# A change to a kernel

A Trainium2 kernel in Tile. Each change is traced through the code before it is run; then its result is given, and at the end why.

## The inputs

From the reference program:

~~~python
D_MODEL = 1024
BATCH = 1
SEQ = 512
DEPTH = 1
MLA_HEADS = 8
MLA_Q_RANK = 384
MLA_KV_RANK = 256
MLA_NOPE = 64
MLA_ROPE = 32
MLA_V = 64
ROPE_BASE = 10000.0
DIFF_HEADS = 4
DIFF_D = 64
IN_SPLITS = (MLA_Q_RANK, MLA_KV_RANK, MLA_ROPE,
             2 * DIFF_HEADS * DIFF_D, 2 * DIFF_HEADS * DIFF_D, DIFF_HEADS * 2 * DIFF_D)
IN_WIDTH = sum(IN_SPLITS)
IN_OFFSETS = tuple(int(v) for v in np.cumsum(IN_SPLITS)[:-1])
REL_BUCKETS = 32
REL_MAX_DIST = 128
MEM_LEN = 256
MEM_HEADS = 4
MEM_HEAD_DIM = D_MODEL // MEM_HEADS
D_FF = 2816
Q_BLOCK = 128
ALPHA = (2.0 * DEPTH) ** 0.25
BETA = (8.0 * DEPTH) ** -0.25
LN_EPS = 1e-5
RMS_EPS = 1e-6
kernel_name = "hybrid_mla_diffattn_macaron_deepnorm"
~~~

The reference program's inputs, by name, type and shape:

~~~text
x: float32 [1, 512, 1024]
mem: float32 [1, 256, 1024]
rel_bias: float32 [32, 8]
ffn1_w1: float32 [1, 1024, 2816]
ffn1_w3: float32 [1, 1024, 2816]
ffn1_w2: float32 [1, 2816, 1024]
ln1_g: float32 [1, 1024]
ln1_b: float32 [1, 1024]
w_in: float32 [1, 1024, 2208]
q_norm_g: float32 [1, 384]
kv_norm_g: float32 [1, 256]
w_q_b: float32 [1, 384, 768]
w_kv_b: float32 [1, 256, 1024]
lam_q1: float32 [1, 64]
lam_k1: float32 [1, 64]
lam_q2: float32 [1, 64]
lam_k2: float32 [1, 64]
diff_norm_g: float32 [1, 128]
w_gate: float32 [1, 1024, 2048]
b_gate: float32 [1, 2048]
w_up_mla: float32 [1, 512, 1024]
w_up_diff: float32 [1, 512, 1024]
w_o: float32 [1, 1024, 1024]
ln2_g: float32 [1, 1024]
ln2_b: float32 [1, 1024]
mem_w_q: float32 [1, 1024, 1024]
mem_w_kv: float32 [1, 1024, 2048]
mem_w_o: float32 [1, 1024, 1024]
ln3_g: float32 [1, 1024]
ln3_b: float32 [1, 1024]
ffn2_w1: float32 [1, 1024, 2816]
ffn2_w3: float32 [1, 1024, 2816]
ffn2_w2: float32 [1, 2816, 1024]
ln4_g: float32 [1, 1024]
ln4_b: float32 [1, 1024]
~~~

## The kernel

This version passes the check below. Parts that the changes do not touch are left out, as marked.

~~~python
import math
from contextlib import ExitStack, contextmanager
import numpy as np
import concourse.bass as bass
import concourse.tile as tile
from concourse import mybir
from concourse._compat import with_exitstack
F32 = mybir.dt.float32
F32R = mybir.dt.float32r
AF = mybir.ActivationFunctionType
ALU = mybir.AluOpType
AX = mybir.AxisListType
PSUM = bass.MemoryType.PSUM
DRAM = bass.MemoryType.DRAM
P = 128
D = 1024
S = 512
NT = S // P
KT = D // P
FF = 2816
NF = FF // P
ALPHA = 2.0 ** 0.25
LN_EPS = 1e-5
RMS_EPS = 1e-6
LAM_INIT = 0.8 - 0.6 * math.exp(0.0)
MLA_SCALE = 96.0 ** -0.5
DIFF_SCALE = 64.0 ** -0.5
MEM_SCALE = 256.0 ** -0.5
NEG = -1e30
REL = 640
SWAP = [(i + 16) % 32 for i in range(32)]
def f32(ap):
    return ap.bitcast(F32)
HOP, SOONER, LATER = 150.0, -2000.0, 4000.0
EARLY = 4
class Op:
    def __init__(self, forms, outs, ins):
        self.forms, self.end = forms, None
        self.reads, self.writes = ({x.tensor.name for x in aps} for aps in (ins, outs))
class Mark:
    def __init__(self):
        self.floor, self.ops = math.inf, ()
    @property
    def at(self):
        return max([self.floor] + [math.inf if op.end is None else op.end + HOP for op in self.ops])
class Issue:
    def __init__(self):
        self.clock, self.fibers, self.count = 0.0, [], 0
        self.free, self.ready, self.pending, self.delay, self.partly = {}, {}, [], 0.0, set()
    def pe(self, call, out, *ins):
        for op in self.conflicts(Op((), [out], ins)):
            self.hurry(op)
        call()
        self.clock = max([self.clock] + [self.ready.get(x.tensor.name, 0.0) + HOP for x in ins if x.tensor.name not in self.partly])
        self.clock += max(math.prod(out.shape[1:]) / 2.4 + 2.5, 107.0)
        self.ready[out.tensor.name] = self.clock + 60.0
    def push(self, forms, outs, ins):
        op = Op(forms, outs, ins)
        op.deps, op.delay = set(self.conflicts(op)), self.delay
        self.pending.append(op)
    def conflicts(self, op):
        return [p for p in self.pending if p.writes & (op.reads | op.writes) or p.reads & op.writes]
    def data(self, op):
        return max([0.0] + [self.ready.get(n, 0.0) + HOP for n in op.reads | op.writes])
    def best(self, op):
        data = self.data(op)
        return min(((max(self.free.get(e, 0.0), data), e, ns, lag, call) for e, ns, lag, call in op.forms), key=lambda f: f[0] + f[2])
    def leave(self, op):
        start, engine, ns, lag, call = self.best(op)
        call()
        self.free[engine] = start + ns
        op.end = start + ns + lag
        for n in op.writes:
            self.ready[n] = op.end
        self.pending.remove(op)
        for p in self.pending:
            p.deps.discard(op)
    def hurry(self, op):
        for p in [p for p in self.pending if p in op.deps]:
            self.hurry(p)
        if op.end is None:
            self.leave(op)
    def first(self):
        free = [(self.best(op)[0], self.data(op) + op.delay, i) for i, op in enumerate(self.pending) if not op.deps]
        start = min(free, default=(math.inf,))[0]
        return min(((due, i, s) for s, due, i in free if s <= start + 100.0), default=(0, None, math.inf))[:0:-1]
    @contextmanager
    def delayed(self, ns):
        self.delay, old = ns, self.delay
        yield
        self.delay = old
    def set(self, mark, *aps):
        names = {x.tensor.name for x in aps}
        mark.ops = [op for op in self.pending if op.writes & names]
        mark.floor = max([self.clock] + [self.ready.get(n, 0.0) + HOP for n in names])
        return mark
    def when(self, *aps):
        return self.set(Mark(), *aps)
    def spawn(self, gen, rank=1, wait=None):
        self.count += 1
        self.fibers.append([rank, self.count, gen, wait])
    def run(self):
        def at(f):
            return 0.0 if f[3] is None else f[3].at if isinstance(f[3], Mark) else 0.0 if f[3]() else math.inf
        while self.fibers or self.pending:
            start, i = self.first()
            if start <= self.clock:
                self.leave(self.pending[i])
                continue
            ready = [f for f in self.fibers if at(f) <= self.clock]
            if not ready:
                self.clock = min([start] + [at(f) for f in self.fibers])
                assert self.clock < math.inf, "every generator waits"
                continue
            f = min(ready, key=lambda f: f[:2])
            try:
                f[3] = next(f[2])
            except StopIteration:
                self.fibers.remove(f)
def form(engine, name, op, args, kw):
    outs = [kw[k] for k in ("out", "accum_out") if kw.get(k) is not None]
    if "out" not in kw:
        outs.append(args[0])
    ins = [x for x in (*args, *kw.values()) if isinstance(x, bass.AP) and not any(x is o for o in outs)]
    n = max(math.prod(x.shape[1:]) for x in outs + ins)
    if name == "scalar":
        ns = 55.0 + n / 1.2 + 93.0 * (len(ins) + len(outs) - 2)
    elif name == "vector":
        fast = sum(math.prod(x.shape[1:]) == n for x in ins) < 2 and not any(x.space == PSUM for x in ins)
        ns = 65.0 + n * (0.55 if fast else 1.04) + 63.0 * sum(math.prod(x.shape[1:]) == 1 for x in ins) * (n > 1)
    else:
        ns = 50.0 if name == "sync" else 120.0 + 80.0 * n
    return (name, ns, 1500.0 if name == "sync" else 0.0, lambda: getattr(engine, op)(*args, **kw)), outs, ins
class Timed:
    def __init__(self, issue, engine, name):
        self.issue, self.engine, self.name = issue, engine, name
    def __getattr__(self, op):
        def call(*args, **kw):
            f, outs, ins = form(self.engine, self.name, op, args, kw)
            self.issue.push([f], outs, ins)
        return call
@with_exitstack
def layer(ctx: ExitStack, tc: tile.TileContext, a: dict, out: bass.AP):
    nc = tc.nc
    const = ctx.enter_context(tc.tile_pool(name="const", bufs=1))
    wraw = ctx.enter_context(tc.tile_pool(name="wraw", bufs=3))
    wsplit = ctx.enter_context(tc.tile_pool(name="wsplit", bufs=5))
    arena = ctx.enter_context(tc.tile_pool(name="arena", bufs=20))
    ppool = ctx.enter_context(tc.tile_pool(name="ppool", bufs=2))
    work = ctx.enter_context(tc.tile_pool(name="work", bufs=7))
    tiny = [ctx.enter_context(tc.tile_pool(name=f"tiny{i}", bufs=n)) for i, n in enumerate((12, 6))]
    psum = ctx.enter_context(tc.tile_pool(name="psum", bufs=8, space=PSUM))
    dram = ctx.enter_context(tc.tile_pool(name="dram", bufs=1, space=DRAM))
    issue = Issue()
    act, dve, pool, sp = (Timed(issue, getattr(nc, e), e) for e in ("scalar", "vector", "gpsimd", "sync"))
    def slot(name, dtype=F32R, shape=None):
        return arena.tile(shape or [P, 2, 512], dtype, tag="slot", name=name)
    banks = {}
    def bank(name):
        for n, ops in list(banks.items()):
            if ops is not None and all(op.end is not None for op in ops):
                del banks[n]
        while len(banks) >= 8:
            n, ops = next((n, ops) for n, ops in banks.items() if ops is not None)
            for op in ops:
                issue.hurry(op)
            del banks[n]
        ps = psum.tile([P, 512], F32, tag="bank", name=name)
        banks[ps.tensor.name] = None
        return ps
    def drop(*tiles):
        for ps in tiles:
            n = ps.tensor.name
            banks[n] = [op for op in issue.pending if n in op.reads]
    def wk(name, dtype=F32):
        return work.tile([P, 512], dtype, tag="wk", name=name)
    def vec(name, n=1):
        return tiny[n > 1].tile([P, n], F32, tag=f"vec{n}", name=name)
    def scaled(out, src, scale=None):
        if scale is None:
            pair = [("scalar", "copy", (out, src), {}), ("vector", "tensor_copy", (out, src), {})]
        else:
            pair = [("scalar", "activation", (out, src, AF.Copy), {"scale": scale}),
                    ("vector", "tensor_scalar", (out, src, scale, None), {"op0": ALU.mult})]
        forms = [form(getattr(nc, e), e, *rest) for e, *rest in pair]
        issue.push([f[0] for f in forms], *forms[0][1:])
    def split(hi, lo, src, scale=None):
        scaled(hi, src, scale)
        if scale is None:
            dve.tensor_tensor(lo, src, f32(hi), op=ALU.subtract)
        else:
            dve.scalar_tensor_tensor(lo, src, scale, f32(hi), op0=ALU.mult, op1=ALU.subtract)
    def matmul(ps, w, x, start, stop, again=False):
        issue.pe(lambda: nc.tensor.matmul(ps, w, x, start=start, stop=stop, skip_group_check=again), ps, w, x)
    def mm3(ps, w, x, first, last, again=False):
        matmul(ps, w[0], x[0], first, False, again)
        matmul(ps, w[0], x[1], False, False, again)
        matmul(ps, w[1], x[0], False, last, again)
    def transpose(ps, src):
        issue.pe(lambda: nc.tensor.transpose(ps, src, ident), ps, src, ident)
    def hl_of(t, *ix):
        return [t[(slice(None), i) + ix] for i in (0, 1)]
    class Weights:
        def __init__(self, depth):
            self.specs, self.tiles, self.held, self.depth = [], {}, 0, depth
        def plan(self, key, src):
            self.specs.append((key, src))
        def fetch(self):
            key, src = self.specs.pop(0)
            if callable(src):
                hl = wsplit.tile([P, 2, 1024], F32R, tag="hl", name=f"{key}_hl")
                with issue.delayed(LATER):
                    src(hl)
                self.tiles[key] = hl
                self.held += 1
                return
            n = src.shape[1]
            raw = wraw.tile([P, 1024], F32, tag="raw", name=f"{key}_raw")
            sp.dma_start(raw[:, :n], src)
            hl = wsplit.tile([P, 2, 1024], F32R, tag="hl", name=f"{key}_hl")
            with issue.delayed(LATER):
                split(hl[:, 0, :n], hl[:, 1, :n], raw[:, :n])
            self.tiles[key] = hl
            self.held += 1
        def fill(self):
            while self.specs and self.held < self.depth:
                self.fetch()
        def take(self, key):
            while key not in self.tiles:
                self.fetch()
            return self.tiles[key]
        def done(self, key):
            del self.tiles[key]
            self.held -= 1
            self.fill()
    W = Weights(5)
    WA = Weights(3)
    ident = const.tile([P, P], F32, name="ident")
    small = const.tile([P, 22], F32, name="small")
    b_gate, g_q, g_kv, g_diff = small[:, 0:16], small[:, 16:19], small[:, 19:21], small[:, 21:22]
    half_b = const.tile([P, 16], F32, name="half_b")
    mhalf = const.tile([P, 4], F32, name="mhalf")
    mask = const.tile([P, S], F32, name="mask")
    hT = [const.tile([P, 4, 2, S], F32R, name=f"hT{i}") for i in range(2)]
    def consts():
        sp.dma_start(ident, a["ident"])
        sp.dma_start(small, a["small"])
        sp.dma_start(mask, a["mask"])
        nc.gpsimd.memset(mhalf, -0.5)
        dve.tensor_scalar(half_b, b_gate, 0.5, None, op0=ALU.mult)
    issue.partly |= {t.tensor.name for t in hT}
    def hk(k, toks=slice(None)):
        return [hT[k // 4][:, k % 4, i, toks] for i in (0, 1)]
    h_raw = []
    def first_loads():
        w = wraw.tile([P, 1024], F32, tag="raw", name="w1_raw")
        hl = wsplit.tile([P, 2, 1024], F32R, tag="hl", name="w1_hl")
        xT = a["xT"].rearrange("(k p) t -> p k t", p=P)
        for k0, k1, x0, x1 in ((0, 2, 0, 1), (2, 4, 1, 2), (4, 8, 2, 4), (8, 8, 4, 6), (8, 8, 6, 8)):
            if k1 > k0:
                c = slice(k0 * P, k1 * P)
                sp.dma_start(w[:, c], a["ffn1_w1"][0][:, c])
            if x0 % 2 == 0:
                h_raw.append(slot(f"xT{x0}", F32))
            raw = h_raw[-1][:, x0 % 2:x0 % 2 + x1 - x0]
            sp.dma_start(raw, xT[:, x0:x1])
            if k1 > k0:
                split(hl[:, 0, c], hl[:, 1, c], w[:, c])
            for k in range(x0, x1):
                split(hT[k // 4][:, k % 4, 0], hT[k // 4][:, k % 4, 1], raw[:, k - x0])
        W.specs.pop(0)
        W.tiles["w1_1_0"] = hl
        W.held = 1
    def project(name, w, toks=slice(None), o=0):
        ps = bank(name)
        for k in range(KT):
            mm3(ps, hl_of(w, slice(o + k * P, o + (k + 1) * P)), hk(k, toks), k == 0, k == KT - 1)
            if k % 2 and k < KT - 1:
                yield
        return ps
    def project_halves(keys, ready):
        ps = [bank(f"p{key}") for key in keys]
        for half in range(2):
            yield ready[2 * half]
            yield ready[2 * half + 1]
            toks = slice(256 * half, 256 * half + 256)
            for j, key in enumerate(keys):
                w = W.take(key)
                for k in range(KT):
                    mm3(ps[j][:, toks], hl_of(w, slice(k * P, (k + 1) * P)), hk(k, toks), k == 0, k == KT - 1)
                    if k % 4 == 3:
                        yield
                if half:
                    W.done(key)
        return ps
    h_dram = [dram.tile([S, D], F32, name=f"h_dram{i}") for i in range(3)]
    h_ready = {(n, t): Mark() for n in range(1, 4) for t in range(NT)}
    class Norm:
        def __init__(self, n):
            self.n = n
            self.g = slot(f"lng{n}", F32, [P, D])
            self.b = slot(f"lnb{n}", F32, [P, D])
            sp.dma_start(self.g, a[f"ln{n}_g"].partition_broadcast(P))
            sp.dma_start(self.b, a[f"ln{n}_b"].partition_broadcast(P))
        def __call__(self, t, acc, sums):
            n = self.n
            issue.delay = SOONER
            nmu = vec(f"nmu{n}_{t}")
            dve.tensor_scalar(nmu, sums[:, 0:1], sums[:, 1:2], -1.0 / D, op0=ALU.add, op1=ALU.mult)
            u = slot(f"u{n}_{t}", F32, [P, D])
            sq = slot(f"sq{n}_{t}", F32, [P, D])
            ssq = vec(f"ssq{n}_{t}")
            act.activation(sq, acc, AF.Square, bias=nmu, accum_out=ssq)
            dve.scalar_tensor_tensor(u, acc, nmu, self.g, op0=ALU.add, op1=ALU.mult)
            rstd = rsqrt_mean(ssq, D, LN_EPS, f"ln{n}_{t}")
            for c in [slice(0, 512), slice(512, D)] if n == 4 else [slice(0, D)]:
                dve.scalar_tensor_tensor(acc[:, c], u[:, c], rstd, self.b[:, c], op0=ALU.mult, op1=ALU.add)
                if n == 4:
                    sp.dma_start(out[t * P:(t + 1) * P, c], acc[:, c])
            issue.delay = 0.0
            if n < 4:
                issue.spawn(self.turn(t, acc), 0, issue.when(acc))
        def turn(self, t, acc):
            n = self.n
            for half in range(2):
                ps = bank(f"trh{n}_{t}_{half}")
                for k in range(4):
                    transpose(ps[:, k * P:(k + 1) * P], acc[:, (4 * half + k) * P:(4 * half + k + 1) * P])
                dst = hT[half][:, :, :, t * P:(t + 1) * P]
                split(dst[:, :, 0], dst[:, :, 1], ps.rearrange("p (k t) -> p k t", k=4))
                if n == 3:
                    for j in range(2):
                        act.copy(h_raw[2 * half + j][:, :, t * P:(t + 1) * P], ps[:, j * 256:(j + 1) * 256].rearrange("p (k t) -> p k t", k=2))
                drop(ps)
            sp.dma_start(h_dram[n - 1][t * P:(t + 1) * P], acc)
            issue.set(h_ready[n, t], *hT)
            yield
    def rsqrt_mean(ssq, n, eps, name, w=1):
        ms = vec(f"ms_{name}", w)
        dve.tensor_scalar(ms, ssq, 1.0 / n, eps, op0=ALU.mult, op1=ALU.add)
        rs = vec(f"rs_{name}", w)
        pool.tensor_tensor(rs, ms, mhalf[:, :w], op=ALU.pow)
        return rs
    class Residual:
        def __init__(self, n, src):
            self.n, self.src, self.acc = n, src, None
        def load(self):
            self.acc = [slot(f"acc{self.n}_{t}", F32, [P, D]) for t in range(NT)]
            for t in range(NT):
                sp.dma_start(self.acc[t], self.src[t * P:(t + 1) * P])
        def add(self, lhs, keys, first, last):
            n = self.n
            if self.acc is None:
                self.load()
            if last:
                norm = Norm(n)
            rhs = [W.take(key) for key in keys]
            m = len(keys)
            for t in range(NT):
                sums = vec(f"sums{n}_{t}", 2) if last else None
                for c in range(2):
                    ps = bank(f"res{n}_{keys[0]}_{t}_{c}")
                    for i in range(m):
                        mm3(ps, lhs(i, t), hl_of(rhs[i], slice(c * 512, c * 512 + 512)), i == 0, i == m - 1)
                    if t == NT - 1 and c == 1:
                        for key in keys:
                            W.done(key)
                    dst = self.acc[t][:, c * 512:(c + 1) * 512]
                    if first:
                        dve.scalar_tensor_tensor(dst, dst, ALPHA, ps, op0=ALU.mult, op1=ALU.add)
                    elif not last:
                        dve.tensor_tensor(dst, dst, ps, op=ALU.add)
                    else:
                        dve.scalar_tensor_tensor(dst, dst, 1.0, ps, op0=ALU.mult, op1=ALU.add, accum_out=sums[:, c:c + 1])
                    drop(ps)
                    if last and c == 1:
                        norm(t, self.acc[t], sums)
                    yield
    groups = [range(2 * g, 2 * g + 2) for g in range(9)] + [range(18, NF)]
    class Pair:
        def __init__(self, name, src, after=None):
            self.name, self.src, self.after, self.b = name, src, after, {}
        def load(self, *blocks):
            for i in blocks:
                if i not in self.b:
                    self.b[i] = slot(f"{self.name}_b{i}", F32, [P, 1024])
                    for w, src in enumerate(self.src):
                        sp.dma_start(self.b[i][:, w * 512:w * 512 + 512], src[i % 2][:, i // 2 * 512:i // 2 * 512 + 512])
        def plan(self):
            for i in ORDER:
                W.plan(f"{self.name}_{i}", lambda hl, i=i: self.make(i, hl))
        def make(self, i, hl):
            b = self.b
            if i == 1:
                self.load(0, 1, 3, 2)
            if self.after and i in (3, 2):
                self.after.load(*((0, 1) if i == 3 else (3, 2)))
            for at, other in {5: ((0, 1),), 6: ((0, 3),), 7: ((1, 3),), 4: ((0, 2),)}.get(i, ()):
                SUM.tensor_tensor(b[at], b[at], b[other], op=ALU.add)
            src = b[{1: 0, 5: 0, 6: 0, 4: 0, 3: 3, 7: 1, 2: 2}[i]]
            split(hl[:, 0], hl[:, 1], src)
            if i == 4:
                b.clear()
    ORDER = (1, 5, 6, 3, 7, 2, 4)
    SUM = dve
    def sums_of_h(n, sums):
        pts = [ppool.tile([P, 2, 13, P], F32R, tag="pt", name=f"S{n}_{i}").rearrange("p a b c -> p (a b c)") for i in range(2)]
        views = [t[:, :3072].rearrange("p (k i t) -> p k i t", k=6, i=2) for t in pts]
        s3 = [slot(f"S3_{n}_{i}") .rearrange("p k (i t) -> p k i t", i=2) for i in range(2)]
        sums[5] = lambda k: [views[0][:, k, i] for i in (0, 1)]
        sums[6] = lambda k: [views[1][:, k, i] for i in (0, 1)]
        sums[3] = lambda k: [views[k // 2][:, 4 + k % 2, i] for i in (0, 1)]
        sums[7] = lambda k: [s3[k // 2][:, k % 2, i] for i in (0, 1)]
        one, two = slice(0, 256), slice(256, 512)
        with issue.delayed(LATER):
            for j in range(2):
                up, low = h_raw[j], h_raw[2 + j]
                kk = slice(2 * j, 2 * j + 2)
                a, b, c = [wk(f"S{n}_{j}{i}").rearrange("p (k t) -> p k t", k=2) for i in "abc"]
                dve.tensor_tensor(a, low[:, :, two], up[:, :, two], op=ALU.subtract)
                split(views[0][:, kk, 0], views[0][:, kk, 1], a)
                dve.scalar_tensor_tensor(b, a, -1.0, up[:, :, one], op0=ALU.mult, op1=ALU.subtract)
                split(views[1][:, kk, 0], views[1][:, kk, 1], b)
                dve.scalar_tensor_tensor(c, b, -1.0, low[:, :, one], op0=ALU.mult, op1=ALU.subtract)
                split(views[j][:, 4:6, 0], views[j][:, 4:6, 1], c)
                dve.tensor_tensor(a, up[:, :, one], up[:, :, two], op=ALU.subtract)
                split(s3[j][:, :, 0], s3[j][:, :, 1], a)
        mark = issue.when(views[0], views[1], s3[0], s3[1])
        h_raw.clear()
        for i, (k0, toks) in {1: (0, one), 2: (4, one), 4: (4, two)}.items():
            sums[i] = lambda k, k0=k0, toks=toks: hk(k0 + k, toks)
        return mark
    def plan_ffn(n, w1, w3, w2):
        for f in groups[0]:
            W.plan(f"w1_{n}_{f}", w1[f])
            W.plan(f"w3_{n}_{f}", w3[f])
        pairs = [Pair(f"wp{n}_{p}", [w[2 * p:2 * p + 2] for w in (w1, w3)]) for p in range(1, NF // 2)]
        for p, q in zip(pairs, pairs[1:]):
            p.after = q
        for g, fs in enumerate(groups):
            if g + 1 < len(groups):
                for f in groups[g + 1][::2]:
                    pairs[f // 2 - 1].plan()
            for f in fs:
                W.plan(f"w2_{n}_{f}", w2[f * P:(f + 1) * P])
    def ffn(n, src, ready=None):
        res = Residual(n, src)
        gT, sums = {}, {}
        def gated(f, pa, pb):
            s = wk(f"s{n}_{f}")
            act.activation(s, pa, AF.Silu)
            dve.scalar_tensor_tensor(s, pb, 0.5, s, op0=ALU.mult, op1=ALU.mult)
            drop(pa, pb)
            gT[f] = slot(f"g{n}_{f}")
            split(gT[f][:, 0], gT[f][:, 1], s)
        def up(fs):
            for f in fs:
                ps = []
                for w in ("w1", "w3"):
                    key = f"{w}_{n}_{f}"
                    ps.append((yield from project(f"p{key}", W.take(key))))
                    W.done(key)
                    yield
                gated(f, *ps)
        def seven(p):
            x, y, z = None, None, None
            def product(ps, i, first):
                hl = W.take(f"wp{n}_{p}_{i}")
                for w in range(2):
                    for k in range(4):
                        o = w * 512 + k * P
                        mm3(ps[:, w * 256:(w + 1) * 256], hl_of(hl, slice(o, o + P)), sums[i](k),
                            first and w == 0 and k == 0, w == 1 and k == 3, not first)
                W.done(f"wp{n}_{p}_{i}")
            def out(dst, c, sign):
                act.activation(dst, c[:, :256], AF.Silu, scale=sign)
                dve.scalar_tensor_tensor(dst, c[:, 256:], 0.5 * sign, dst, op0=ALU.mult, op1=ALU.mult)
            one, two = slice(0, 256), slice(256, 512)
            gw = [wk(f"gw{n}_{p}_{i}") for i in range(2)]
            f0, f1 = 2 * p, 2 * p + 1
            x = bank(f"px{n}_{p}")
            product(x, 1, True)
            p1 = wk(f"p1_{n}_{p}")
            act.copy(p1, x)
            yield
            z = bank(f"pz{n}_{p}")
            product(z, 5, True)
            p5 = wk(f"p5_{n}_{p}")
            act.copy(p5, z)
            yield
            product(x, 6, False)
            u2 = wk(f"u2_{n}_{p}")
            act.copy(u2, x)
            yield
            product(z, 3, False)
            dve.tensor_tensor(u2, u2, z, op=ALU.add)
            drop(z)
            out(gw[1][:, one], u2, -1.0)
            yield
            product(x, 7, False)
            dve.tensor_tensor(p5, p5, x, op=ALU.add)
            out(gw[1][:, two], p5, -1.0)
            gT[f1] = slot(f"g{n}_{f1}")
            split(gT[f1][:, 0], gT[f1][:, 1], gw[1])
            yield
            y = bank(f"py{n}_{p}")
            product(y, 2, True)
            dve.tensor_tensor(p1, p1, y, op=ALU.add)
            drop(y)
            out(gw[0][:, one], p1, 1.0)
            yield
            product(x, 4, False)
            out(gw[0][:, two], x, 1.0)
            drop(x)
            gT[f0] = slot(f"g{n}_{f0}")
            split(gT[f0][:, 0], gT[f0][:, 1], gw[0])
            yield
        def down(g):
            yield from res.add(lambda i, t: hl_of(gT[groups[g][i]], slice(t * P, (t + 1) * P)),
                               [f"w2_{n}_{f}" for f in groups[g]], g == 0, g == len(groups) - 1)
        if ready:
            keys = [f"w{w}_{n}_{f}" for f in groups[0] for w in (1, 3)]
            ps = yield from project_halves(keys, ready)
            gated(groups[0][0], *ps[:2])
            gated(groups[0][1], *ps[2:])
            mark = sums_of_h(n, sums)
        else:
            mark = sums_of_h(n, sums)
            yield from up(groups[0])
        yield mark
        res.load()
        for g in range(len(groups)):
            if g + 1 < len(groups):
                for f in groups[g + 1][::2]:
                    yield from seven(f // 2)
            yield from down(g)
    bias_dram = dram.tile([8, 32 * REL], F32, name="bias_dram")
    def bias_table():
        rel = const.tile([33, 8], F32, name="rel")
        nc.vector.memset(rel[32:33], NEG)
        sp.dma_start(rel[0:32], a["rel_bias"])
        hot = arena.tile([33, REL], F32, tag="slot", name="hot")
        sp.dma_start(hot, a["onehot"])
        rows = arena.tile([8, REL], F32, tag="slot", name="rows")
        for c in range(2):
            ps = bank(f"rel{c}")
            matmul(ps[:8, :320], rel, hot[:, c * 320:(c + 1) * 320], True, True)
            dve.tensor_scalar(rows[:, c * 320:(c + 1) * 320], ps[:8, :320], -1.0, None, op0=ALU.mult)
            drop(ps)
        sp.dma_start(bias_dram.rearrange("h (p m) -> h p m", p=32), rows.unsqueeze(1).broadcast_to([8, 32, REL]))
    neglam = const.tile([P, 1], F32, name="neglam")
    gd = const.tile([P, 1], F32, name="gd")
    def lam_calc():
        room = slot("lam", F32, [P, 1024])
        lam = room[:, :256].rearrange("p (a b) -> p a b", a=4)
        sp.dma_start(room[:, :256], a["lam"].partition_broadcast(P))
        pr = room[:, 256:384].rearrange("p (a b) -> p a b", a=2)
        dve.tensor_tensor(pr, lam[:, 0::2], lam[:, 1::2], op=ALU.mult)
        e = room[:, 384:386]
        dve.tensor_reduce(e, pr, axis=AX.X, op=ALU.add)
        act.activation(e, e, AF.Exp)
        dve.tensor_scalar(neglam, e[:, 1:2], e[:, 0:1], -LAM_INIT, op0=ALU.subtract, op1=ALU.add)
        dve.tensor_scalar(gd, g_diff, 1.0 - LAM_INIT, None, op0=ALU.mult)
    mix = {}
    c_done, projected, mla_scored, diff_done = Mark(), Mark(), Mark(), [Mark() for _ in range(4)]
    om_done, qk_done, vd_done = Mark(), [Mark() for _ in range(4)], Mark()
    def plan_mixer():
        for j in range(EARLY):
            W.plan(f"w_gm{j}", a["w_gate"][j])
        for k in range(0, KT, 2):
            W.plan(f"w_cq{k}", a["w_cq"][:, k * 384:(k + 2) * 384])
        for k in range(0, KT, 3):
            W.plan(f"w_ckv{k}", a["w_ckv"][:, k * 288:min(k + 3, KT) * 288])
        for j in range(EARLY, KT):
            W.plan(f"w_gm{j}", a["w_gate"][j])
        for c in range(4):
            W.plan(f"w_vd{c}", a["w_vd"][:, c * D:(c + 1) * D])
        def qk(d):
            W.plan(f"w_qd{d}", a["w_qd"][d])
            W.plan(f"w_kd{d}", a["w_kd"][d])
        qk(0)
        for j in range(2):
            W.plan(f"w_um{j}", a["w_up_mla"][j])
        qk(1)
        for j in range(2, 4):
            W.plan(f"w_um{j}", a["w_up_mla"][j])
        qk(2)
        for j in range(2):
            W.plan(f"w_gd{j}", a["w_gate"][8 + j])
        qk(3)
        for j in range(2, KT):
            W.plan(f"w_gd{j}", a["w_gate"][8 + j])
        for j in range(4):
            W.plan(f"w_ud{j}", a["w_up_diff"][j])
        for k in range(KT):
            W.plan(f"w_o{k}", a["w_o"][k * P:(k + 1) * P])
        WA.plan("w_kn", a["w_kn"])
        for i in range(2):
            WA.plan(f"w_qr{i}", a["w_qr"][i])
            WA.plan(f"w_v{i}", a["w_kvv"][i])
            WA.plan(f"w_qn{i}", a["w_qn"][i])
    def transposed_p(pt, i, e, name):
        ps = bank(f"trp_{name}")
        for kb in range(i + 1):
            transpose(ps[:, kb * P:(kb + 1) * P], e[:, kb * P:(kb + 1) * P])
        dst = pt[:, :, i:4 * i + 1:3, :]
        split(dst[:, 0], dst[:, 1], ps[:, :(i + 1) * P].rearrange("p (k t) -> p k t", k=i + 1))
        drop(ps)
# ... lines 609 to 660 left out
    def rope(ps, rows, name):
        cos, sin = mix["cs"][:, 0], mix["cs"][:, 1]
        r, sw = wk(f"rope_r{name}"), wk(f"rope_s{name}")
        dve.tensor_tensor(r[rows], ps[rows], cos[rows], op=ALU.mult)
        dve.stream_shuffle(sw[rows], ps[rows], SWAP)
        drop(ps)
        dve.tensor_tensor(sw[rows], sw[rows], sin[rows], op=ALU.mult)
        dve.tensor_tensor(r[rows], r[rows], sw[rows], op=ALU.add)
        return r
    class Count:
        def __init__(self, n, mark=None):
            self.n, self.mark = n, mark or Mark()
        def hit(self, *aps):
            self.n -= 1
            if self.n == 0:
                issue.set(self.mark, *aps)
    live = [0]
    def room(n):
        return lambda: live[0] + n <= 7
    def mla():
# ... lines 681 to 686 left out
        for h in range(8):
# ... lines 688 to 740 left out
            pt = ppool.tile([P, 2, 13, P], F32R, tag="pt", name=f"ptm{h}")
# ... lines 742 to 755 left out
                def turn(i=i, e=e, pt=pt, h=h, turned=turned):
                    transposed_p(pt, i, e, f"m{h}_{i}")
                    live[0] -= 1
                    turned.hit(pt)
                    yield
# ... lines 761 to 779 left out
    def diff():
# ... lines 781 to 783 left out
        for d in range(4):
# ... lines 785 to 789 left out
            at = ppool.tile([P, 2, 13, P], F32R, tag="pt", name=f"ptd{d}")
# ... lines 791 to 812 left out
                def turn(i=i, n=n, e=es[0], at=at, d=d, o_ps=o_ps, weighed=weighed):
                    transposed_p(at, i, e, f"d{d}_{i}")
                    live[0] -= 2
                    yield issue.when(at)
                    o = o_ps[i // 2][:, i % 2]
                    for kb in range(i + 1):
                        v = vd[kb][:, :, d * P:(d + 1) * P]
                        matmul(o, at[:, 0, 3 * kb + i], v, kb == 0, False)
                        matmul(o[:, 0], at[:, 1, 3 * kb + i], v[:, 0], False, kb == i)
                    weighed.hit()
# ... lines 823 to 856 left out
        def gate(b, j, ps=None):
            if ps is None:
                ps = yield from project(f"pg{b}{j}", W.take(f"w_g{b}{j}"))
                W.done(f"w_g{b}{j}")
            if j % 2 == 0:
                gates[b, j // 2] = slot(f"g{b}{j // 2}", F32)
            i = j if b == "m" else 8 + j
            act.activation(gates[b, j // 2][:, j % 2], ps, AF.Tanh, bias=half_b[:, i:i + 1], scale=0.5)
            drop(ps)
            yield
        def up(b, j, src):
            w = W.take(f"w_u{b}{j // 2}")
            ps = bank(f"py{b}{j}")
            for k in range(4):
                o = (j % 2) * 512 + k * P
                mm3(ps, hl_of(w, slice(o, o + P)), hl_of(src[k]), k == 0, k == 3)
            if j % 2:
                W.done(f"w_u{b}{j // 2}")
            g = gates[b, j // 2][:, j % 2]
            dve.scalar_tensor_tensor(g, g, 1.0, ps, op0=ALU.add, op1=ALU.mult)
            drop(ps)
            yield
# ... lines 879 to 949 left out
    def out_proj(n, w, src, xT, sizes):
        res = Residual(n, src)
        k0 = 0
        for m in sizes:
            if n == 3 and k0 + m == KT:
                h_raw.extend(slot(f"hraw{j}", F32) for j in range(4))
            if n == 2 and k0 + m == KT:
                load_mem()
            yield from res.add(lambda i, t: hl_of(xT[k0 + i], slice(t * P, (t + 1) * P)), [f"{w}{k}" for k in range(k0, k0 + m)], k0 == 0, k0 + m == KT)
            k0 += m
    def plan_mem():
        for j in range(KT):
            W.plan(f"mem_wk{j}", a["mem_wk"][j])
        for j in range(KT):
            W.plan(f"mem_wq{j}", a["mem_w_q"][j])
        for c in range(2):
            for q in range(4):
                W.plan(f"mem_wv{c}_{q}", a["mem_wv"][c][:, q * D:(q + 1) * D])
        for k in range(KT):
            W.plan(f"mem_w_o{k}", a["mem_w_o"][k * P:(k + 1) * P])
    mem_scored, mem_q, mem_v, mem_out = [Mark() for _ in range(2)], [Mark() for _ in range(2)], [Mark() for _ in range(2)], Mark()
    def mem_heads(kk, q, vv, oT):
        outs = Count(2, mem_out)
        pv = [Mark(), Mark()]
        for hp in range(2):
# ... lines 975 to 977 left out
            pt = [ppool.tile([P, 2, 2, 512], F32R, tag="pt", name=f"ptx{hp}_{s}") for s in range(2)]
# ... lines 979 to 996 left out
                def turn(i=i, e=e, pt=pt, hp=hp, turned=turned):
                    ps = bank(f"trx{hp}_{i}")
                    for b in range(4):
                        transpose(ps[:, b * P:(b + 1) * P], e[:, b * P:(b + 1) * P])
                    live[0] -= 1
                    for s in range(2):
                        dst = pt[s][:, :, :, i * P:(i + 1) * P]
                        split(dst[:, 0], dst[:, 1], ps[:, s * 256:(s + 1) * 256].rearrange("p (b t) -> p b t", b=2))
                    drop(ps)
                    turned.hit(*pt)
                    yield
# ... lines 1008 to 1027 left out
    def load_mem():
        for p in range(4):
            m = slot(f"memT{p}")
            raw = wk(f"memT_raw{p}")
            sp.dma_start(raw.rearrange("p (k t) -> p k t", k=2), a["memT"].rearrange("(k p) t -> p k t", p=P)[:, 2 * p:2 * p + 2])
            split(m[:, 0], m[:, 1], raw)
            memT.append(m)
    def memory():
        def mk(k, toks):
            return hl_of(memT[k // 2], slice((k % 2) * 256 + toks.start, (k % 2) * 256 + toks.stop))
# ... lines 1038 to 1081 left out
    def tables():
        mark = Mark()
        mark.floor = 200000.0
        yield mark
        consts()
        bias_table()
        lam_calc()
    def main():
        first_loads()
        W.fill()
        issue.spawn(tables(), 8)
        yield from ffn(1, a["x"])
        yield from mixer()
        W.depth = 5
        yield from memory()
        W.depth = 5
        yield from ffn(4, h_dram[2], [h_ready[3, t] for t in range(NT)])
# ... lines 1099 to 1104 left out
def _buckets():
    n = np.arange(511, 511 - REL, -1)
    nf = np.maximum(n, 1).astype(np.float32)
    large = 16 + (np.log(nf / np.float32(16)) / np.float32(math.log(8)) * np.float32(16)).astype(np.int32)
    b = np.where(n < 16, n, np.minimum(large, 31))
    return np.where(n < 0, 32, b)
def _constants():
    hot = (np.arange(33)[:, None] == _buckets()[None, :]).astype(np.float32)
    i = np.arange(P)
    mask = np.concatenate([np.zeros((P, S - P)), np.where(i[None, :] <= i[:, None], 0.0, -NEG)], axis=1).astype(np.float32)
    inv = (np.float32(10000.0) ** (-np.arange(0, 32, 2, dtype=np.float32) / np.float32(32))).astype(np.float32)
    ang = np.arange(S).astype(np.float32)[:, None] * inv[None, :]
    cos, sin = np.cos(ang).T, np.sin(ang).T
    rope = np.stack([np.tile(np.concatenate([cos, cos]), (4, 1)), np.tile(np.concatenate([-sin, sin]), (4, 1))], axis=1)
    return {"onehot": hot, "mask": mask, "ident": np.eye(P, dtype=np.float32), "rope": rope.astype(np.float32)}
def _stationary(w):
    k, n = w.shape
    return w.reshape(k // P, P, n // P, P).transpose(2, 1, 0, 3).reshape(n // P, P, k)
def _moving(w):
    k, n = w.shape
    return w.reshape(k // P, P, n).transpose(1, 0, 2).reshape(P, -1)
# ... lines 1126 to 1157 left out
def kernel(**inputs):
# ... lines 1159 to 1162 left out
    for name, v in _layout(inputs).items():
        arrays[f"in_{name}"] = v
        args[name] = nc.dram_tensor(f"in_{name}", v.shape, mybir.dt.from_np(v.dtype), kind="ExternalInput").ap()
    out = nc.dram_tensor("out_0", (S, D), F32, kind="ExternalOutput").ap()
# ... lines 1167 to 1171 left out
~~~

## The check

Each version is built for the chip and then run in the instruction-level simulator with its race detector on. The run must end, and the outputs must be finite and agree with the reference within bounds. A version can fail by a data race, a semaphore race, a deadlock, NaN or inf, wrong values, a read of memory that it has not written, or a refusal by the build. The simulator fills memory that was never written with NaN and refuses most reads of bytes that still belong to an earlier tile. Tile gives a tile its slot at its first write; tiles of one tag take their slots in the order in which the code first writes them, while other ready work may be reordered; a deadlock over slots is found when the kernel is built.

## Change 1, to the kernel above

~~~diff
--- before.py
+++ after.py
@@ -145,7 +145,7 @@
     const = ctx.enter_context(tc.tile_pool(name="const", bufs=1))
     wraw = ctx.enter_context(tc.tile_pool(name="wraw", bufs=3))
     wsplit = ctx.enter_context(tc.tile_pool(name="wsplit", bufs=5))
-    arena = ctx.enter_context(tc.tile_pool(name="arena", bufs=20))
+    arena = ctx.enter_context(tc.tile_pool(name="arena", bufs=13))
     ppool = ctx.enter_context(tc.tile_pool(name="ppool", bufs=2))
     work = ctx.enter_context(tc.tile_pool(name="work", bufs=7))
     tiny = [ctx.enter_context(tc.tile_pool(name=f"tiny{i}", bufs=n)) for i, n in enumerate((12, 6))]
~~~

### Trace

1. The diff has one hunk. `arena` goes from `bufs=20` to `bufs=13`. Tag "slot" therefore has 13 slots, shared by `slot(...)`, `hot` and `rows`. No shape, index, PSUM bank or other pool changes.

2. Space. A slot is `[P, 2, 512]` of 4-byte elements: 2 x 512 x 4 = 4096 bytes per partition. The pool shrinks from 81920 to 53248 bytes, so SBUF pressure falls. The build cannot run out of space through this change.

3. Can a smaller pool expose stale bytes or a race? Tile orders a slot's next owner behind the accesses of its previous owner. Too few slots appear as waiting, not as wrong data. The question left is whether every wait can end.

4. FFN start. `first_loads` writes four `h_raw` tiles, `sums_of_h` writes two `s3` tiles, and `h_raw` is last read there. A pair loads four blocks. That is 4 + 2 + 4 = 10, and `h_raw` leaves before much more is required.

5. FFN middle trip. Held are `acc` (4), `s3` (2), `gT` of group g (2) and the next pair's blocks (4): 12. `gT[f1]` takes slot 13 and `gT[f0]` is a fourteenth tile. Is this a cycle? `down(g)` comes later in the code and frees two `gT` tiles. It reads `gT` of group g, `w2` and `acc`, not `gT[f0]`. They are other ready work and may be scheduled first, so this shortage alone gives a stall.

6. Prefetch at the end of `down(g)`. Making block 3 runs `self.after.load(0, 1)`: `acc` 4 + `s3` 2 + `gT` 2 + current blocks 4 + new blocks 2 = 14. Blocks 3 and 1 of the current pair end at `make(7)`, which needs a `wsplit` slot freed by `w2` and nothing from the new blocks. This also drains. On the last trip there is no next pair, and `Norm` adds `lng`, `lnb`, `u` and `sq`: 4 + 2 + 2 = 8 beside the last `gT`.

7. Mixer. `gate` allocates `slot(f"g{b}{j // 2}", F32)`, four for "m". The plan puts all `w_gm` before `w_vd`. `up` rewrites those same tiles in place with `g`, so the result outlives `up`; its final reader is left out.

8. `diff` reads `vd[kb][:, :, d * P:(d + 1) * P]` for kb 0 to 3 and d 0 to 3. Four value tiles of 512 columns thus last through head 3. The allocating lines are left out; a hi/lo pair over 512 columns is exactly one slot.

9. `up(b, j, src)` reads `src[k]` for k 0 to 3 with `hl_of(src[k])`: four full-width head outputs per branch. For "d", the outputs of heads 0, 1 and 2 must be kept until head 3 is done. The plan places `w_gd0` and `w_gd1` between `qk(2)` and `qk(3)`, so the first "d" gate can also be held.

10. Count near head 3: gates m 4, `vd` 4, finished outputs 3, gate d 1 make 12. The query and key of head 3 make 14 if each takes one slot. Can something drain, as in step 5? `vd` waits for head 3's weighing, the outputs and gate d wait for `up` of "d", and that waits for head 3. Every holder waits for the tile without a slot, so reordering gives no escape. The exact moments sit in the left-out parts of `diff` and `finish`, so this is likely rather than certain from print.

11. Memory. `load_mem` writes four `memT` slots. Planned order is eight `mem_wk`, eight `mem_wq`, then `mem_wv`. Keys for 256 memory tokens by 1024 features as hi/lo fill 4 slots, queries for 512 tokens 8, values 4. With `memT` that is 4 + 4 + 8 + 4 = 20, which equals the old `bufs`. `memT` stays until the values are projected. Scoring the first heads might release some keys and queries, and the code for that is left out; the need still lies far above 13.

12. PSUM banks, `wk` and `vec` tags are untouched. `live[0] + n <= 7` guards `work`, not the arena, and no printed guard limits arena tiles as `bank` does for PSUM.

13. Weighing. FFN shortages drain by reordering; the mixer has long-lived tiles whose release depends on tiles still needing slots, and memory plausibly repeats that. The expected first failure is a slot cycle found when the kernel is built. The remaining doubt is in the unseen allocation and release lines.

Verdict before the run: it deadlocks (chance of passing: 6 in 100).

### Result

The version deadlocked.

~~~text
DeadlockException: Deadlock detected!
Tile w2_1_15_raw_2635 (needed by I-2637, InstDMACopy from kernel.py::133) is waiting for a slot of tag 'raw' of pool 'wraw' (bufs=3); all of that tag's slots are held by w2_1_12_raw_2297, w2_1_13_raw_2328, w2_1_14_raw_2604.
Tile wp1_7_3_hl_2190 (needed by I-2194, InstTensorCopy from kernel.py::133) is waiting for a slot of tag 'hl' of pool 'wsplit' (bufs=5); all of that tag's slots are held by w2_1_10_hl_1966, w2_1_11_hl_1997, wp1_7_1_hl_2026, wp1_7_5_hl_2058, wp1_7_6_hl_2090.
Tile g1_12_2091 (needed by I-2116, InstTensorCopy from kernel.py::133) is waiting for a slot of tag 'slot' of pool 'arena' (bufs=13); all of that tag's slots are held by S3_1_0_116, S3_1_1_117, acc1_0_330, acc1_1_331, acc1_2_332, acc1_3_333, g1_10_1784, g1_11_1720, g1_13_2027, wp1_7_b0_1859, wp1_7_b1_1860, wp1_7_b2_1900, wp1_7_b3_1899.
If the tiles on a line above must be live at the same time, raise bufs= for their tag or give some of them another tag.
  line 1167, in kernel: with tile.TileContext(nc) as tc:
~~~

## Why change 1 failed

Another version passed the same check. Against the failing version:

~~~diff
--- before.py
+++ after.py
@@ -145,7 +145,7 @@
     const = ctx.enter_context(tc.tile_pool(name="const", bufs=1))
     wraw = ctx.enter_context(tc.tile_pool(name="wraw", bufs=3))
     wsplit = ctx.enter_context(tc.tile_pool(name="wsplit", bufs=5))
-    arena = ctx.enter_context(tc.tile_pool(name="arena", bufs=13))
+    arena = ctx.enter_context(tc.tile_pool(name="arena", bufs=20))
     ppool = ctx.enter_context(tc.tile_pool(name="ppool", bufs=2))
     work = ctx.enter_context(tc.tile_pool(name="work", bufs=7))
     tiny = [ctx.enter_context(tc.tile_pool(name=f"tiny{i}", bufs=n)) for i, n in enumerate((12, 6))]
@@ -405,7 +405,7 @@
     SUM = dve
     def sums_of_h(n, sums):
         pts = [ppool.tile([P, 2, 13, P], F32R, tag="pt", name=f"S{n}_{i}").rearrange("p a b c -> p (a b c)") for i in range(2)]
-        views = [t[:, :3072].rearrange("p (k i t) -> p k i t", k=6, i=2) for t in pts]
+        views = [t[:, 104:3176].rearrange("p (k i t) -> p k i t", k=6, i=2) for t in pts]
         s3 = [slot(f"S3_{n}_{i}") .rearrange("p k (i t) -> p k i t", i=2) for i in range(2)]
         sums[5] = lambda k: [views[0][:, k, i] for i in (0, 1)]
         sums[6] = lambda k: [views[1][:, k, i] for i in (0, 1)]
~~~

The message names thirteen arena holders: `S3_1_0` and `S3_1_1` (2), `acc1_0` to `acc1_3` (4), `g1_10` and `g1_11` (2), `g1_13` (1) and `wp1_7_b0` to `wp1_7_b3` (4). That is 2 + 4 + 2 + 1 + 4 = 13. `gT[f0] = slot(f"g{n}_{f0}")` then asks for `g1_12`, a fourteenth.

The exits close on one another. `s3` and `acc` are read again by later trips of the FFN, so neither can leave here. The `wp1_7` blocks end only with the later `make` calls, which need `hl` slots. All five of those are held by `w2_1_10`, `w2_1_11` and three `wp1_7` splits; `wp1_7_3` waits. The three `raw` slots hold `w2_1_12` to `w2_1_14`, so `w2_1_15` waits too. `g1_10`, `g1_11`, `w2_1_10` and `w2_1_11` end with `down` of group (10, 11), which the code writes after the split into `g1_12`. The message does not say why that `down` was not ordered first.

The deciding rule comes from the message: tiles of a tag that must be live together need that many `bufs`. `bufs=20` removes the shortage by giving `g1_12` a slot. The second hunk only shifts `views` inside the `pt` tiles and changes no arena tile; the passing kernel at the top has `bufs=20` without it.

On a chip. The build stops while the instructions are being ordered, so no program exists and nothing reaches a chip.

The trace in hindsight. The forecast was right, but by a wrong cause: it placed the cycle in the mixer, while the message places it in the first FFN.

Step 5 counted the true fourteen, `g1_12` included; that shortage is in the reported deadlock.

Step 6 is false at "This also drains" for pair 7: all five `hl` slots were held and `wp1_7_3` waited.

Step 13 is false at "FFN shortages drain by reordering".

Steps 8 to 11 rested on left-out lines or guessed slot counts. Whether mixer or memory also deadlock at 13 slots was not run; at 20 the passing version builds. Steps 2 and 3 hold.

To carry over. When a pool's `bufs` is cut, count the tiles live at each allocation; where the count exceeds the slots, do not assume later code will free one until the tiles it still has to write are shown to have a free slot in their tags, and nothing it needs waits, by data or by the order of first writes within a tag, for the tile without a slot.
